# A change to a kernel

A Trainium2 kernel in Tile for eight cores. Each change is traced through the code before it is run; then its result is given, and at the end why.

## The inputs

From the reference program:

~~~python
D_MODEL = 1024
BATCH = 1
SEQ = 2048
DEPTH = 1
SB_HEADS = 8
SB_HEAD_DIM = 64
SB_WIDTH = SB_HEADS * SB_HEAD_DIM
SB_BLOCK = 128
DN_HEADS = 4
DN_HEAD_DIM = 128
DN_WIDTH = DN_HEADS * DN_HEAD_DIM
DN_CHUNK = 64
CONV_WIDTH = 4
MIX_WIDTH = SB_WIDTH + DN_WIDTH
IN_WIDTH = 3 * SB_WIDTH + 4 * DN_WIDTH + 2 * DN_HEADS
D_FF = 4 * D_MODEL
N_MOD = 6
EPS = 1e-6
kernel_name = "stickbreak_gdn_hybrid_adaln"
_drawn_inputs = setup_float32
def setup_float32(seed: int = 0) -> dict:
    key = jax.random.key(0)
    ks = jax.random.split(key, 20)
    f32 = jnp.float32
    x = jax.random.normal(ks[0], (BATCH, SEQ, D_MODEL), f32)
    c = jax.random.normal(ks[1], (BATCH, D_MODEL), f32)
    w_ada = jax.random.normal(ks[2], (DEPTH, D_MODEL, N_MOD * D_MODEL), f32) * (0.5 * D_MODEL ** -0.5)
    b_ada = jax.random.normal(ks[3], (DEPTH, N_MOD * D_MODEL), f32) * 0.01
    norm_mix = 1.0 + 0.02 * jax.random.normal(ks[4], (DEPTH, D_MODEL), f32)
    norm_mlp = 1.0 + 0.02 * jax.random.normal(ks[5], (DEPTH, D_MODEL), f32)
    w_in = jax.random.normal(ks[6], (DEPTH, D_MODEL, IN_WIDTH), f32) * D_MODEL ** -0.5
    sb_q_norm = 1.0 + 0.02 * jax.random.normal(ks[7], (DEPTH, SB_HEAD_DIM), f32)
    sb_k_norm = 1.0 + 0.02 * jax.random.normal(ks[8], (DEPTH, SB_HEAD_DIM), f32)
    conv_w = jax.random.normal(ks[9], (DEPTH, CONV_WIDTH, 3 * DN_WIDTH), f32) * CONV_WIDTH ** -0.5
    a_log = jnp.log(jax.random.uniform(ks[10], (DEPTH, DN_HEADS), f32, 1.0, 16.0))
    dt = jnp.exp(jax.random.uniform(ks[11], (DEPTH, DN_HEADS), f32, np.log(1e-3), np.log(1e-1)))
    dt_bias = dt + jnp.log(-jnp.expm1(-dt))
    dn_out_norm = 1.0 + 0.02 * jax.random.normal(ks[12], (DEPTH, DN_HEAD_DIM), f32)
    w_out = jax.random.normal(ks[13], (DEPTH, MIX_WIDTH, D_MODEL), f32) * MIX_WIDTH ** -0.5
    w_ff1 = jax.random.normal(ks[14], (DEPTH, D_MODEL, D_FF), f32) * D_MODEL ** -0.5
    w_ff2 = jax.random.normal(ks[15], (DEPTH, D_FF, D_MODEL), f32) * D_FF ** -0.5
    return {"x": x, "c": c, "w_ada": w_ada, "b_ada": b_ada, "norm_mix": norm_mix,
            "norm_mlp": norm_mlp, "w_in": w_in, "sb_q_norm": sb_q_norm, "sb_k_norm": sb_k_norm,
            "conv_w": conv_w, "a_log": a_log, "dt_bias": dt_bias, "dn_out_norm": dn_out_norm,
            "w_out": w_out, "w_ff1": w_ff1, "w_ff2": w_ff2}
def setup_float32(seed=0):
    import zlib
    import numpy as np
    out = dict(_drawn_inputs(seed))
    spreads = {}
    factors = {'b_ada': 3.541,
     'norm_mix': 8.0,
     'norm_mlp': 6.284,
     'sb_q_norm': 8.0,
     'sb_k_norm': 8.0,
     'a_log': 3.101,
     'dn_out_norm': 8.0}
    for name, (base, spread) in spreads.items():
        noise = np.random.default_rng([zlib.crc32(name.encode()), seed]).standard_normal(out[name].shape)
        drawn = base * np.exp(spread * noise) if base else spread * noise
        out[name] = __import__('jax').numpy.asarray(drawn.astype(out[name].dtype))
    for name, factor in factors.items():
        out[name] = (out[name] * factor).astype(out[name].dtype)
    return out
def setup_inputs():
    return {k: jnp.asarray(v).astype(jnp.bfloat16) for k, v in setup_float32(0).items()}
~~~

## The kernel

This version passes the check below. Parts that the changes do not touch are left out, as marked.

~~~python
from contextlib import ExitStack
import numpy as np
import ml_dtypes
import concourse.bass as bass
from concourse import mybir
BF = mybir.dt.bfloat16
F32 = mybir.dt.float32
AF = mybir.ActivationFunctionType
OP = mybir.AluOpType
ALL = [list(range(8))]
P = 128
EPS = 1e-6
DBG = None
def input_shard_spec():
    ax = ("core_a", "core_b", "hbm")
    return {"x": (None, ax, None)}
def _consts():
    i = np.arange(P)
    r, c = i[:, None], i[None, :]
    bf = {
        "ident": (r == c),
        "blk64": (r // 64 == c // 64),
# ... lines 23 to 37 left out
def kernel(tc, ins, outs):
    nc = tc.nc
    V, S, G, T_ = nc.vector, nc.scalar, nc.gpsimd, nc.tensor
    pid = nc.partition_id()
# ... lines 42 to 44 left out
    out = outs[0]
    def dbg(name, ap):
        if DBG is not None:
            DBG(nc, name, ap)
# ... lines 49 to 57 left out
    pc = es.enter_context(tc.tile_pool(name="pc", bufs=1))
    psum = es.enter_context(tc.tile_pool(name="psum", bufs=4, space=bass.MemoryType.PSUM))
    def mm(shape, dt=F32):
        return psum.tile(shape, dt, tag="mm", name="mm", bufs=4)
    nacc = [0]
    def acc(shape, dt=F32, s=None):
        if s is None:
            s = nacc[0] % 2
            nacc[0] += 1
        return psum.tile(shape, dt, tag="acc%d" % s, name="acc", bufs=2)
    SY = nc.sync
    xs = pc.tile([P, 2, 1024], BF, name="xs")
    cT = pc.tile([P, 8], BF, name="cT")
    cb = pc.tile([P, len(bn), P], BF, name="cb")
    cf = pc.tile([P, len(fn), P], F32, name="cf")
    pt = pc.tile([P, 4], F32, name="pt")
    bT = pc.tile([P, 6], BF, name="bT")
    nmT = pc.tile([P, 16], BF, name="nmT")
    gq = pc.tile([P, 1], BF, name="gq")
    cw = pc.tile([P, 3, 4], BF, name="cw")
    al = pc.tile([P, 2], BF, name="al")
    gon = pc.tile([P, 1], BF, name="gon")
    mid = ExitStack()
    gd = mid.enter_context(tc.tile_pool(name="gd", bufs=1))
    wk = mid.enter_context(tc.tile_pool(name="wk", bufs=3))
    gb = mid.enter_context(tc.tile_pool(name="gb", bufs=1))
    dr = es.enter_context(tc.tile_pool(name="dr", bufs=1, space=bass.MemoryType.DRAM))
    late = ExitStack()
    ph = late.enter_context(tc.tile_pool(name="ph", bufs=1, side="right"))
    early = ExitStack()
    p0 = early.enter_context(tc.tile_pool(name="p0", bufs=1, side="right"))
    wae = p0.tile([P, 8, 256], BF, name="wae")
    W0 = ph.tile([P, 8, 322], BF, name="W0")
    W1 = ph.tile([P, 8, 384], BF, name="W1")
    onesr = pc.tile([1, 512], BF, name="onesr")
    nc.vector.memset(onesr[:], 1.0)
    ab8 = ph.tile([P, 8, 8], BF, name="ab8")
    B = {k: cb[:, i, :] for i, k in enumerate(bn)}
    FC = {k: cf[:, i, :] for i, k in enumerate(fn)}
    par0, par1 = pt[:, 0:1], pt[:, 1:2]
    wi = ins["w_in"][0, :, :].rearrange("(k p) c -> p k c", p=P)
    wa_v = ins["w_ada"][0, :, :].rearrange("(k p) c -> p k c", p=P)
    def wseg(w, d, s, n):
        SY.dma_start(out=w[:, :, d:d + n], in_=wi[:, :, bass.ds(s, n)], allow_slow_non_contiguous=True)
    SY.dma_start(out=cT[:], in_=ins["c"][0, :].rearrange("(k p) -> p k", p=P), allow_slow_non_contiguous=True)
    SY.dma_start(out=xs[:, 0, :], in_=ins["x"][0, 0:P, :])
    SY.dma_start(out=wae[:], in_=wa_v[:, :, bass.ds(pid * 256, 256)])
    SY.dma_start(out=xs[:, 1, :], in_=ins["x"][0, P:2 * P, :])
    S.preload_act_table_set("natural_log_exp_and_others")
    SY.dma_start(out=cb[:, 0:2, :], in_=cb_d[:, 0:2 * P].rearrange("p (n c) -> p n c", c=P))
    SY.dma_start(out=bT[:, 0:2], in_=ins["b_ada"][0, bass.ds(pid * 256, 256)].rearrange("(k p) -> p k", p=P), allow_slow_non_contiguous=True)
    SY.dma_start(out=nmT[:, 0:8], in_=ins["norm_mix"][0, :].rearrange("(k p) -> p k", p=P), allow_slow_non_contiguous=True)
    wseg(W0, 128, 1024 + pid * 64, 64)
    SY.dma_start(out=ab8[:], in_=wi[:, :, 3584:3592], allow_slow_non_contiguous=True)
    SY.dma_start(out=pt[:], in_=pt_d[bass.ds(pid, 1), :, :].rearrange("a p c -> (a p) c"))
    SY.dma_start(out=gq[0:64, :], in_=ins["sb_q_norm"][0, :].rearrange("(p o) -> p o", o=1))
    SY.dma_start(out=gq[64:128, :], in_=ins["sb_k_norm"][0, :].rearrange("(p o) -> p o", o=1))
# ... lines 115 to 117 left out
    def loads_b():
        for g in (1, 0, 2):
            SY.dma_start(out=cw[:, g, :], in_=ins["conv_w"][0, :, bass.ds(g * 512 + hd * 128, 128)].rearrange("t p -> p t"), allow_slow_non_contiguous=True)
        SY.dma_start(out=al[:, 0:1], in_=ins["a_log"][0:1, bass.ds(hd, 1)].to_broadcast([P, 1]))
        SY.dma_start(out=al[:, 1:2], in_=ins["dt_bias"][0:1, bass.ds(hd, 1)].to_broadcast([P, 1]))
        SY.dma_start(out=cf[:], in_=cf_d[:, :].rearrange("p (n c) -> p n c", c=P))
        SY.dma_start(out=cb[:, 2:, :], in_=cb_d[:, 2 * P:].rearrange("p (n c) -> p n c", c=P))
        for i, g in enumerate((0, 2, 3)):
            wseg(W1, 128 * i, 1536 + 512 * g + hd * 128, 128)
        SY.dma_start(out=gon[:], in_=ins["dn_out_norm"][0, :].rearrange("(p o) -> p o", o=1))
        SY.dma_start(out=bT[:, 2:6], in_=ins["b_ada"][0, bass.ds(2048 + pid * 512, 512)].rearrange("(k p) -> p k", p=P), allow_slow_non_contiguous=True)
        SY.dma_start(out=nmT[:, 8:16], in_=ins["norm_mlp"][0, :].rearrange("(k p) -> p k", p=P), allow_slow_non_contiguous=True)
    epsb = pc.tile([P, 1], F32, name="epsb")
    V.memset(epsb[:], EPS)
    one1 = pc.tile([P, 1], F32, name="one1")
    V.memset(one1[:], 1.0)
    def sigm(o, i):
        V.tensor_scalar(o, i, -1.0, 80.0, OP.mult, OP.min)
        S.activation(o, o, AF.Exp)
        V.tensor_scalar(o, o, 1.0, None, OP.add)
        V.reciprocal(o, o)
    es.enter_context(tc.manual_schedule(engines={mybir.EngineType.Activation}))
    start_order = es.enter_context(ExitStack())
    start_order.enter_context(tc.manual_schedule(engines={mybir.EngineType.Activation, mybir.EngineType.Pool}))
    cs32 = pc.tile([P, 8], F32, name="cs32")
    scv = pc.tile([P, 8], BF, name="scv")
    sigm(cs32[:], cT[:])
    V.tensor_tensor(scv[:], cs32[:], cT[:], OP.mult)
    ss = pc.tile([P, 2], F32, name="ss")
    rx = pc.tile([P, 2], F32, name="rx")
    xn = p0.tile([P, 2, 1024], BF, name="xn")
    for t in range(2):
        S.activation(xn[:, t, :], xs[:, t, :], AF.Square, accum_out=ss[:, t:t + 1])
        S.activation(rx[:, t:t + 1], ss[:, t:t + 1], AF.Ln, bias=epsb[:], scale=1.0 / 1024)
        S.activation(rx[:, t:t + 1], rx[:, t:t + 1], AF.Exp, scale=-0.5)
    def modvec(w, n, b0, nm, pool=None):
        mps = (pool or mm)([P, n])
        for i in range(n):
            for k in range(8):
                T_.matmul(mps[:, i:i + 1], w[:, k, i * P:(i + 1) * P], scv[:, k:k + 1], start=k == 0, stop=k == 7)
        ml_ = pc.tile([P, n], F32, name=nm + "l")
        V.tensor_tensor(ml_[:], mps[:], bT[:, b0:b0 + n], OP.add)
        return ml_, pc.tile([P, 8, n], F32, name=nm)
    mEl, mET = modvec(wae, 2, 0, "mE")
    xTs = []
    for t in range(2):
        V.tensor_scalar(xn[:, t, :], xs[:, t, :], rx[:, t:t + 1], None, OP.mult)
        tp = mm([P, 8, P], BF)
        for k in range(8):
            T_.transpose(tp[:, k, :], xn[:, t, k * P:(k + 1) * P], B["ident"])
        xT = p0.tile([P, 8, P], BF, name="xT%d" % t)
        V.tensor_copy(xT[:, 0:4, :], tp[:, 0:4, :])
        S.activation(xT[:, 4:8, :], tp[:, 4:8, :], AF.Copy)
        xTs.append(xT)
    hT = [ph.tile([P, 8, 8, P], BF, name="hT%d" % t) for t in range(2)]
    with tc.collective(replica_groups=ALL, shared_outs=[mET[:], hT[0][:], hT[1][:]], sems=3, stream="x0") as cc:
        for i, (dst, src) in enumerate(((mET, mEl), (hT[0], xTs[0]), (hT[1], xTs[1]))):
            d = dst[:] if i == 0 else dst[:].rearrange("p r k t -> p r (k t)")
            f = src[:] if i == 0 else src[:].rearrange("p k t -> p (k t)")
            inc = cc.remote_dma_broadcast_einops(d, f, remote_sem=cc.sems[i], repeat="R p f -> S p R f")
            cc.wait_inc(cc.sems[i], inc, acquire=[dst[:]])
    V.tensor_copy(cb[:, 2, 0:1], hT[0][:, 0, 0, 0:1])
    V.tensor_copy(cf[:, 0, 0:1], hT[0][:, 0, 0, 0:1])
    V.tensor_copy(W1[:, 0, 0:1], hT[0][:, 0, 0, 0:1])
    for g in range(3):
        V.tensor_copy(cw[:, g, 0:1], xTs[1][:, 0, 0:1])
    V.tensor_copy(al[:, 0:1], xTs[1][:, 0, 0:1])
    loads_b()
    mE = mET[:].rearrange("p a b -> p (a b)")
    am = pc.tile([P, 16], F32, name="am")
    V.tensor_copy(W0[:, :, 192:193], ab8[:, :, bass.ds(hd, 1)])
    V.tensor_copy(W0[:, :, 193:194], ab8[:, :, bass.ds(hd + 4, 1)])
    start_pe = es.enter_context(ExitStack())
    start_pe.enter_context(tc.manual_schedule(engines={mybir.EngineType.Activation, mybir.EngineType.Pool, mybir.EngineType.PE}))
    dum = acc([P, 512])
    for i in range(16):
        T_.matmul(dum[:], xTs[1][:, i % 8, :], xTs[1][:, 0:4, :], start=True, stop=True)
    shb = pc.tile([P, 8], BF, name="shb")
    V.tensor_copy(shb[:], mE[:, 0:8])
    V.scalar_tensor_tensor(am[:, 0:8], mE[:, 8:16], 1.0, nmT[:, 0:8], OP.add, OP.mult)
    bps = mm([P, 260])
    for k in range(8):
        T_.matmul(bps[0:1, 0:194], shb[:, k:k + 1], W0[:, k, 0:194], start=k == 0, stop=k == 7)
    for k in range(8):
        T_.matmul(bps[:, 256:257], W0[:, k, 194:322], shb[:, k:k + 1], start=k == 0, stop=k == 7)
    brow_ = pc.tile([1, 194], BF, name="brow_")
    V.tensor_copy(brow_[:], bps[0:1, 0:194])
    bcol = pc.tile([P, 4], F32, name="bcol")
    V.tensor_copy(bcol[:, 1:2], bps[:, 256:257])
    for k in range(8):
        if k % 3 == 2:
            S.activation(W0[:, k, :], W0[:, k, :], AF.Copy, scale=am[:, k:k + 1])
        else:
            V.tensor_scalar(W0[:, k, :], W0[:, k, :], am[:, k:k + 1], None, OP.mult)
    def wg(g, k):
        if g == 1:
            return W0[:, k, 194:322]
        i = {0: 0, 2: 1, 3: 2}[g]
        return W1[:, k, 128 * i:128 * i + 128]
# ... lines 217 to 219 left out
            off[q, kb] = o_
            o_ += min(512, 512 * (q + 1) - 128 * kb)
    gqs = pc.tile([P, 1], F32, name="gqs")
    qk = gd.tile([P, 2048], BF, name="qk")
    kz = gd.tile([P, 2048], BF, name="kz", tag="kz")
    G.memset(kz[64:128, :], 0.0)
    qk4 = qk[:].rearrange("p (r t c) -> p r t c", t=2, c=P)
    kz4 = kz[:].rearrange("p (r t c) -> p r t c", t=2, c=P)
    vp = gd.tile([P, 16, P], BF, name="vp")
    ab = gd.tile([P, 16, 2], F32, name="ab")
    diag = gd.tile([P, 3, 4, P], BF, name="diag", tag="diag")
    for g in (1, 0, 2):
        for t in range(4):
            G.tensor_scalar(diag[:, g, t, :], B["ident"], cw[:, g, t:t + 1], None, OP.mult)
    raw = gd.tile([P, 4, 1040], BF, name="raw", tag="raw")
    gz = gd.tile([P, 1024], BF, name="gz")
    sil = gd.tile([P, 3, 1024], BF, name="sil", tag="sil")
    gz4 = gz[:].rearrange("p (s t c) -> p s t c", t=2, c=P)
    def gdn_proj(t, gs):
        for g in gs:
            ps = acc([P, 4, P])
            for k in range(8):
                T_.matmul(ps[:], wg(g, k), hT[t][:, bass.ds(par * 4, 4), k, :],
                          start=k == 0, stop=k == 7)
            if g < 3:
                dst = raw[:, g, 8:1032].rearrange("p (s t c) -> p s t c", t=2, c=P)[:, :, t, :]
            else:
                dst = gz4[:, :, t, :]
            if g != 2:
                V.tensor_scalar(dst, ps[:], bcol[:, g:g + 1], None, OP.add)
            else:
                S.activation(dst, ps[:], AF.Identity, bias=bcol[:, g:g + 1])
    def a_proj(t, g):
        ps = acc([P, 4, P])
        T_.matmul(ps[:], brow_[0:1, 0:P], onesr[0:1, :], start=True, stop=False)
        for k in range(8):
            T_.matmul(ps[:], W0[:, k, 0:P], hT[t][:, 4 * g:4 * g + 4, k, :], start=False, stop=k == 7)
        return ps
    def a_sq(ps):
        sq = wk.tile([P, 512], BF, name="sq", bufs=2)
        S.activation(sq[:], ps[:].rearrange("p a b -> p (a b)"), AF.Square)
        return sq
    def a_fin(ps, sq, t, g):
        s2 = mm([P, 512])
        T_.matmul(s2[:], B["blk64"], sq[:], start=True, stop=True)
        rs = wk.tile([P, 512], F32, name="rs", bufs=2)
        S.activation(rs[:], s2[:], AF.Ln, bias=epsb[:], scale=1.0 / 64)
        S.activation(rs[:], rs[:], AF.Exp, scale=-0.5)
        V.scalar_tensor_tensor(qk4[:, 4 * g:4 * g + 4, t, :], ps[:], gqs[:], rs[:].rearrange("p (a b) -> p a b", a=4), OP.mult, OP.mult)
        nc.sync.dma_start(out=kz4[0:64, 4 * g:4 * g + 4, t, :], in_=qk4[64:128, 4 * g:4 * g + 4, t, :])
    def v_proj(t, g):
        pv = mm([P, 4, 66])
        for j in range(4):
            T_.matmul(pv[:, j, :], onesr[0:1, 0:P], brow_[0:1, 128:194], start=True, stop=False)
            for k in range(8):
                T_.matmul(pv[:, j, :], hT[t][:, 4 * g + j, k, :], W0[:, k, 128:194], start=False, stop=k == 7)
        sl = slice(8 * g + t, 8 * g + t + 7, 2)
        V.tensor_scalar(vp[:, sl, 0:64], pv[:, :, 0:64], par0, None, OP.mult)
        V.tensor_scalar(vp[:, sl, 64:128], pv[:, :, 0:64], par1, None, OP.mult)
        V.tensor_copy(ab[:, sl, :], pv[:, :, 64:66])
    sp = gd.tile([P, 17408], BF, name="sp")
    ztiles = ([(kb, q) for kb in range(15, 3, -1) for q in (3, 2) if kb - 4 * (3 - q) >= 0 for kb in (kb - 4 * (3 - q),)]
              + [(kb, 3) for kb in range(3, -1, -1)] + [(kb, 1) for kb in range(7, -1, -1)] + [(kb, 0) for kb in range(3, -1, -1)])
    def softplus(n):
        for _ in range(n):
            if not ztiles:
                return
            kb, q = ztiles.pop(0)
            c0 = max(128 * kb, 512 * q)
            n = 512 * (q + 1) - c0
            ps = acc([P, 512])
            T_.matmul(ps[:, 0:n], kz[:, 128 * kb:128 * kb + P], qk[:, c0:c0 + n], start=True, stop=True)
            o = off[q, kb]
            S.activation(sp[:, o:o + n], ps[:, 0:n], AF.Softplus)
            if c0 == 128 * kb:
                G.tensor_tensor(sp[:, o:o + P], sp[:, o:o + P], B["strict"], OP.mult)
    def halo(g, pool):
        ps = pool([P, 4])
        for k in range(8):
            T_.matmul(ps[:, 0:3], wg(g, k), hT[1][:, 3, k, 125:128], start=k == 0, stop=k == 7)
        V.tensor_scalar(raw[:, g, 5:8], ps[:, 0:3], bcol[:, g:g + 1], par1, OP.add, OP.mult)
    def conv(g, pool):
        for tt in range(2):
            ps = pool([P, 512])
            for t in range(4):
                T_.matmul(ps[:], diag[:, g, t, :], raw[:, g, 5 + t + 512 * tt:517 + t + 512 * tt], start=t == 0, stop=t == 3)
            S.activation(sil[:, g, 512 * tt:512 * tt + 512], ps[:], AF.Silu)
    lnd = pc.tile([P, 1], F32, name="lnd")
    V.memset(lnd[:], float(-0.5 * np.log(128.0)))
    qn = gb.tile([P, 2, 1024], BF, name="qn")
    def l2(g, pool):
        for tt in range(2):
            cs = slice(512 * tt, 512 * tt + 512)
            sq = wk.tile([P, 512], BF, name="sq", bufs=2)
            V.tensor_tensor(sq[:], sil[:, g, cs], sil[:, g, cs], OP.mult)
            s2 = pool([P, 512])
            T_.matmul(s2[:], B["ones"], sq[:], start=True, stop=True)
            rs = wk.tile([P, 512], F32, name="rs", bufs=2)
            S.activation(rs[:], s2[:], AF.Ln, bias=epsb[:])
            rb = wk.tile([P, 512], BF, name="rb", bufs=2)
            if g == 0:
                S.activation(rb[:], rs[:], AF.Exp, scale=-0.5, bias=lnd[:])
            else:
                S.activation(rb[:], rs[:], AF.Exp, scale=-0.5)
            V.tensor_tensor(qn[:, g, cs], sil[:, g, cs], rb[:], OP.mult)
    NLE = "natural_log_exp_and_others"
    early.close()
    V.tensor_scalar(gqs[0:64, :], gq[0:64, :], 0.125, None, OP.mult)
    V.tensor_copy(gqs[64:128, :], gq[64:128, :])
    gdn_proj(0, (1,))
# ... lines 330 to 335 left out
    gdn_proj(1, (1,))
    halo(1, mm)
    for g in range(2):
        a_fin(pa0[g], sqs[g], 0, g)
    shb2 = pc.tile([P, 8], BF, name="shb2")
    V.tensor_copy(shb2[:], raw[:, 1, 8:16])
    V.tensor_copy(shb2[:], shb[:])
    bps1 = acc([P, 4])
    for g in (0, 2, 3):
        for k in range(8):
# ... lines 346 to 356 left out
    abo = gb.tile([P, 8, 2], F32, name="abo")
    V.tensor_scalar(abo[:], ab[:, 0:8, :], par0, None, OP.mult)
    V.scalar_tensor_tensor(abo[:], ab[:, 8:16, :], par1, abo[:], OP.mult, OP.add)
    alf = gb.tile([P, 2], F32, name="alf")
    S.activation(alf[:], al[:], AF.Copy)
    nea = gb.tile([P, 1], F32, name="nea")
    S.activation(nea[:], alf[:, 0:1], AF.Exp)
    gt = gb.tile([P, 8], F32, name="gt")
    ya = gb.tile([P, 8], F32, name="ya")
    yb = gb.tile([P, 8], F32, name="yb")
# ... lines 367 to 372 left out
    bet = gb.tile([P, 8], F32, name="bet")
# ... lines 374 to 382 left out
    e3 = gb.tile([P, 3, 8], F32, name="e3")
    gcol = gb.tile([P, 8], F32, name="gcol")
# ... lines 385 to 390 left out
    beg = gb.tile([P, 8], F32, name="beg")
    V.tensor_tensor(beg[:], bet[:], eg, OP.mult)
    nbet = gb.tile([P, 8], F32, name="nbet")
    V.tensor_scalar(nbet[:], bet[:], -1.0, None, OP.mult)
    ug = gb.tile([P, 8, P], F32, name="ug", tag="ug")
    idb = gb.tile([P, 8, P], BF, name="idb", tag="idb")
    V.tensor_tensor(ug[:], FC["tri"].unsqueeze(1).to_broadcast([P, 8, P]), gt[:].unsqueeze(2).to_broadcast([P, 8, P]), OP.mult)
    V.tensor_tensor(idb[:], B["ident"].unsqueeze(1).to_broadcast([P, 8, P]), nbet[:].unsqueeze(2).to_broadcast([P, 8, P]), OP.mult)
    dec = gb.tile([P, 8, P], BF, name="dec")
    decb = gb.tile([P, 8, P], BF, name="decb", tag="decb")
    egr = gb.tile([P, 1024], BF, name="egr", tag="egr")
# ... lines 402 to 409 left out
    difa = gb.tile([P, 8, P], F32, name="difa", tag="ug")
# ... lines 411 to 415 left out
    def decay_k():
        for h in range(2):
            hs = slice(4 * h, 4 * h + 4)
            S.activation(dec[:, hs, :], difs[h], AF.Exp)
            brow = mm([P, 4, P])
            for j in range(4):
                T_.matmul(brow[:, j, :], B["ones"], idb[:, 4 * h + j, :], start=True, stop=True)
            V.tensor_tensor(decb[:, hs, :], brow[:], dec[:, hs, :], OP.mult)
            G.tensor_tensor(dec[:, hs, :], dec[:, hs, :], B["incl"].unsqueeze(1).to_broadcast([P, 4, P]), OP.mult)
    def decay_q():
        for h in range(2):
            S.activation(egr[:, 512 * h:512 * h + 512], rpss[h][:].rearrange("p a b -> p (a b)"), AF.Exp)
    a_fin(pa1[1], sqs[1], 1, 1)
    decay_k()
    gdn_proj(1, (2,))
    start_pe.close()
    start_order.close()
    decay_q()
    dbg("qk", qk[:])
    qe = gb.tile([P, 1024], BF, name="qe")
    MT = gb.tile([P, 8, P], BF, name="MT", tag="MT")
    IT = gb.tile([P, 8, P], BF, name="IT")
    for h in range(2):
        hs = slice(4 * h, 4 * h + 4)
        kps = mm([P, 4, P])
        for j in range(4):
            cs = slice((4 * h + j) * P, (4 * h + j + 1) * P)
            T_.matmul(kps[:, j, :], qn[:, 1, cs], qn[:, 1, cs], start=True, stop=True)
        V.tensor_tensor(MT[:, hs, :], kps[:], decb[:, hs, :], OP.mult)
    kbe = gb.tile([P, 8, P], BF, name="kbe", tag="kbe")
    kdc = gb.tile([P, 8, P], BF, name="kdc")
    vb = gb.tile([P, 8, P], BF, name="vb")
    X = gb.tile([P, 8, P], BF, name="X", tag="X")
    Y = gb.tile([P, 8, P], BF, name="Y")
    idB = B["ident"].unsqueeze(1).to_broadcast([P, 4, P])
    for l in range(7):
        sz = 1 << l
        if l:
            levT = B["levT%d" % l].rearrange("p (b w s) -> p b w s", w=2, s=sz)[:, :, 0, :].unsqueeze(1).to_broadcast([P, 4, 64 // sz, sz])
        def cols(a, w):
            return a.rearrange("p n (b w s) -> p n b w s", w=2, s=sz)[:, :, :, w, :]
        def cmp(a):
            return a.rearrange("p n (b s) -> p n b s", s=sz)
        for h in range(2):
# ... lines 460 to 469 left out
            Pm = wk.tile([P, 4, P], BF, name="Pm")
# ... lines 471 to 483 left out
            if l < 6:
                V.tensor_tensor(Xe, Xe, cmp(xp[:]), OP.add)
            V.tensor_tensor(Yo, Yo, cmp(yp[:]), OP.add)
    nwT = gb.tile([P, 8, P], BF, name="nwT", tag="idb")
    for h in range(2):
        hs = slice(4 * h, 4 * h + 4)
        tp = mm([P, 4, P], BF)
        for j in range(4):
            T_.transpose(tp[:, j, :], qn[:, 1, (4 * h + j) * P:(4 * h + j + 1) * P], B["ident"])
        def col(v):
            return v[:, hs].unsqueeze(2).to_broadcast([P, 4, P])
        V.tensor_tensor(kbe[:, hs, :], tp[:], col(beg), OP.mult)
        V.tensor_tensor(kdc[:, hs, :], tp[:], col(ekd), OP.mult)
    for h in range(2):
        wp = mm([P, 4, P])
        for j in range(4):
            T_.matmul(wp[:, j, :], kbe[:, 4 * h + j, :], Y[:, 4 * h + j, :], start=True, stop=True)
        V.tensor_scalar(nwT[:, 4 * h:4 * h + 4, :], wp[:], -1.0, None, OP.mult)
    for g in (0, 3):
        softplus(7)
        gdn_proj(0, (g,))
        if g < 3:
            halo(g, acc)
        softplus(7)
        gdn_proj(1, (g,))
    softplus(100)
    conv(2, acc)
    conv(0, acc)
    S.activation(gz[:], gz[:], AF.Silu)
    V.tensor_scalar(gz[:], gz[:], gon[:], None, OP.mult)
    dbg("sil", sil[:])
    S.preload_act_table_set(NLE)
    l2(0, acc)
    dbg("qn", qn[:])
    for h in range(2):
        hs = slice(4 * h, 4 * h + 4)
        ips = acc([P, 4, P])
        for j in range(4):
            cs = slice((4 * h + j) * P, (4 * h + j + 1) * P)
            T_.matmul(ips[:, j, :], qn[:, 1, cs], qn[:, 0, cs], start=True, stop=True)
        V.tensor_tensor(IT[:, hs, :], ips[:], dec[:, hs, :], OP.mult)
        G.tensor_tensor(qe[:, 512 * h:512 * h + 512], qn[:, 0, 512 * h:512 * h + 512], egr[:, 512 * h:512 * h + 512], OP.mult)
    late.close()
    pwe = es.enter_context(tc.tile_pool(name="pwe", bufs=1, side="right"))
    wal = gb.tile([P, 8, 512], BF, name="wal", tag="snd")
    SY.dma_start(out=wal[:], in_=wa_v[:, :, bass.ds(2048 + pid * 512, 512)])
    w1v = ins["w_ff1"][0, :, :].rearrange("(k p) c -> p k c", p=P)
    w2v = ins["w_ff2"][0, :, :].rearrange("(k p) c -> p k c", p=P)
    mLl, mLT = modvec(wal, 4, 2, "mL", acc)
    with tc.collective(replica_groups=ALL, shared_outs=[mLT[:]], sems=1, stream="m") as cc:
        inc = cc.remote_dma_broadcast_einops(mLT[:], mLl[:], remote_sem=cc.sems[0], repeat="R p f -> S p R f")
        cc.wait_inc(cc.sems[0], inc, acquire=[mLT[:]])
    mL = mLT[:].rearrange("p a b -> p (a b)")
    V.scalar_tensor_tensor(am[:, 8:16], mL[:, 16:24], 1.0, nmT[:, 8:16], OP.add, OP.mult)
    gbc = pwe.tile([P, 2, 1024], F32, name="gbc")
    grow = dr.tile([2, 1024], F32, name="grow")
    for i, base in enumerate((0, 24)):
        SY.dma_start(out=grow[i, :].rearrange("(k p) -> p k", p=P), in_=mL[:, base:base + 8], allow_slow_non_contiguous=True)
    for i in range(2):
        SY.dma_start(out=gbc[:, i, :], in_=grow[i:i + 1, :].to_broadcast([P, 1024]))
    wo = pwe.tile([P, 8, 1024], BF, name="wo")
    SY.dma_start(out=wo[:], in_=ins["w_out"][0, :, :].rearrange("(k p) c -> p k c", p=P))
    NE = 3
    w1 = [pwe.tile([P, 8, 512], BF, name="w1_%d" % i) for i in range(NE)]
    for i in range(NE):
        SY.dma_start(out=w1[i][:], in_=w1v[:, :, 512 * i:512 * i + 512])
    for h in range(2):
        hs = slice(4 * h, 4 * h + 4)
        tp = mm([P, 4, P], BF)
        for j in range(4):
            T_.transpose(tp[:, j, :], sil[:, 2, (4 * h + j) * P:(4 * h + j + 1) * P], B["ident"])
        V.tensor_tensor(vb[:, hs, :], tp[:], bet[:, hs].unsqueeze(2).to_broadcast([P, 4, P]), OP.mult)
    Sf = [gb.tile([P, 2, P], F32, name="Sf%d" % i) for i in range(2)]
    Sb = gd.tile([P, 9, 2, P], BF, name="Sb", tag="raw")
    vn = gd.tile([P, 8, P], BF, name="vn", tag="diag")
    Sall = gb.tile([P, 8, P], F32, name="Sall", tag="ug")
    V.memset(Sf[0][:, 0, :], 0.0)
    V.tensor_copy(Sf[0][:, 1, :], B["ident"])
    V.tensor_copy(Sb[:, 0, :, :], Sf[0][:])
    for n in range(8):
# ... lines 564 to 567 left out
        vt = wk.tile([P, 2, P], BF, name="vt", bufs=2)
# ... lines 569 to 573 left out
    with tc.collective(replica_groups=ALL, shared_outs=[Sall[:]], sems=1, stream="m") as cc:
        inc = cc.remote_dma_broadcast_einops(Sall[:], Sf[0][:, 0, :], remote_sem=cc.sems[0], repeat="R p f -> S p R f")
        cc.wait_inc(cc.sems[0], inc, acquire=[Sall[:]])
    phT = gb.tile([P, 8, P], BF, name="phT", tag="kbe")
    tp = mm([P, 8, P], BF)
# ... lines 579 to 581 left out
    def scan_fix():
        Si = gb.tile([P, P], BF, name="Si")
        V.tensor_scalar(Si[:], Sall[:, bass.ds(hd * 2, 1), :].rearrange("p a c -> p (a c)"), par1, None, OP.mult)
        for h in range(2):
            hs = slice(4 * h, 4 * h + 4)
            fp = mm([P, 4, P])
            for j in range(4):
                T_.matmul(fp[:, j, :], phT[:, 4 * h + j, :], Si[:], start=True, stop=True)
            V.tensor_tensor(Sb[:, hs, 0, :], fp[:], Sb[:, hs, 0, :], OP.add)
        for h in range(2):
            hs = slice(4 * h, 4 * h + 4)
            up = mm([P, 4, P])
            for j in range(4):
                n = 4 * h + j
                T_.matmul(up[:, j, :], Y[:, n, :], vb[:, n, :], start=True, stop=False)
                T_.matmul(up[:, j, :], nwT[:, n, :], Sb[:, n, 0, :], start=False, stop=True)
            V.tensor_copy(vn[:, hs, :], up[:])
    snd = gb.tile([P, 2, 8, 256], BF, name="snd", tag="snd")
    gst = {}
    def gdn_a(h):
        op = mm([P, 4, P])
        for j in range(4):
            n = 4 * h + j
            T_.matmul(op[:, j, :], Sb[:, n, 0, :], qe[:, n * P:(n + 1) * P], start=True, stop=False)
            T_.matmul(op[:, j, :], vn[:, n, :], IT[:, n, :], start=False, stop=True)
        sq = wk.tile([P, 512], BF, name="sq", bufs=2)
        S.activation(sq[:], op[:].rearrange("p a b -> p (a b)"), AF.Square)
        gst[h] = op, sq
    def gdn_b(h):
        op, sq = gst[h]
        s2 = mm([P, 512])
        T_.matmul(s2[:], B["ones"], sq[:], start=True, stop=True)
        rs = wk.tile([P, 512], F32, name="rs", bufs=2)
        S.activation(rs[:], s2[:], AF.Ln, bias=epsb[:], scale=1.0 / 128)
        S.activation(rs[:], rs[:], AF.Exp, scale=-0.5)
        gst[h] = op, rs
    def gdn_c(h):
        op, rs = gst[h]
        V.tensor_tensor(rs[:], rs[:], gz[:, 512 * h:512 * h + 512], OP.mult)
        for d in range(2):
            V.tensor_tensor(snd[:, 1, 4 * d + 2 * h:4 * d + 2 * h + 2, :],
                            op[:].rearrange("p (a b) c -> p a (b c)", a=2),
                            rs[:].rearrange("p (a b) -> p a b", a=2), OP.mult)
    mrg = pc.tile([P, 8, 256], BF, name="mrg")
    x1p = {}
    def a2a(w):
        rcv = gd.tile([P, 8, 256], BF, name="rcv%d" % w, tag=("kz", "raw")[w])
        with tc.collective(replica_groups=ALL, shared_outs=[rcv[:]], sems=1, stream=("x0", "x1")[w]) as cc:
            inc = cc.remote_dma_broadcast_einops(rcv[:], snd[:, w], remote_sem=cc.sems[0], rearrange="R p S f -> S p R f")
            cc.wait_inc(cc.sems[0], inc, acquire=[rcv[:]])
        rv = rcv[:].rearrange("p (a two) f -> p a two f", two=2)
        if w:
            V.tensor_copy(mrg[:, 4:8, :], rv[:, :, bass.ds(hf, 1), :].rearrange("p a o f -> p a (o f)"))
        else:
            V.tensor_copy(mrg[0:64, 0:4, :], rv[0:64, :, 0, :])
            V.tensor_copy(mrg[64:128, 0:4, :], rv[64:128, :, 1, :])
    def warm(l, r, n):
        ps = acc([P, 512])
        for _ in range(n):
            T_.matmul(ps[:], l, r, start=True, stop=True)
    def wout(t, hh, w):
        cs = slice(512 * hh, 512 * hh + 512)
        if w:
            x1p[t, hh] = mm([P, 512])
            T_.matmul(x1p[t, hh][:], B["ident"], xs[:, t, cs], start=True, stop=False)
        for k in range(4):
            T_.matmul(x1p[t, hh][:], mrg[:, 4 * w + k, t * P:(t + 1) * P], wo[:, 4 * w + k, cs], start=False, stop=w == 0 and k == 3)
    order = {0: [(3, kb) for kb in range(15, -1, -1)] + [(0, kb) for kb in range(3, -1, -1)],
             1: [(2, kb) for kb in range(11, -1, -1)] + [(1, kb) for kb in range(7, -1, -1)]}
    def width(q, kb):
        return min(512, 512 * (q + 1) - 128 * kb)
    beta = {}
    e2s = [gb.tile([P, 1024], F32, name="e2a"), gd.tile([P, 1024], F32, name="e2b", tag="sil")]
    bts = [[gb.tile([P, 1024], BF, name="bt0"), gb.tile([P, 1024], BF, name="bt1", tag="MT")],
           [gb.tile([P, 1024], BF, name="bt2", tag="X"), gb.tile([P, 1024], BF, name="bt3", tag="decb")]]
    def beta_pair(s, i):
        if i >= 10:
            return
        (q, ka), (_, kb) = order[s][2 * i], order[s][2 * i + 1]
        na, nb = width(q, ka), width(q, kb)
        o = off[q, ka]
        e2 = e2s[s]
        S.activation(e2[:, 0:na + nb], sp[:, o:o + na + nb], AF.Exp, scale=-1.0)
        bt = bts[s][i % 2]
        G.tensor_scalar(bt[:, 0:na + nb], e2[:, 0:na + nb], -1.0, 1.0, OP.mult, OP.add)
        beta[q, ka], beta[q, kb] = bt[:, 0:na], bt[:, na:na + nb]
    bank = {}
    for s in range(2):
        beta_pair(s, 0)
    for step in range(20):
        if step == 3:
            S.activation(gbc[:, 0, 0:1], gbc[:, 0, 0:1], AF.Copy)
        if 4 <= step < 12:
            k = step - 4
            S.activation(wo[:, k, 0:1], wo[:, k, 0:1], AF.Copy)
            for c in (0, 512):
                V.tensor_tensor(wo[:, k, c:c + 512], wo[:, k, c:c + 512], gbc[:, 0, c:c + 512], OP.mult)
        if step == 12:
            scan_fix()
        if step in (14, 15):
            gdn_a(step - 14)
        if step in (15, 16):
            gdn_b(step - 15)
        if step in (16, 17):
            gdn_c(step - 16)
        if step == 17:
            a2a(1)
        for s in range(2):
            q, kb = order[s][step]
            first, last = kb == 4 * q + 3, kb == 0
            if first:
                bank[q] = (acc([P, 512], s=s), acc([P, 512], s=s))
            Sp, Op = bank[q]
            n = width(q, kb)
# ... lines 696 to 698 left out
            E = wk.tile([P, 512], BF, name="E", bufs=4)
            S.activation(E[:, 0:n], Sp[:, c0:512], AF.Exp)
            if not last:
                T_.matmul(Sp[:, c0:512], B["nrem"], sp[:, o:o + n], start=False, stop=False, skip_group_check=True)
            V.tensor_tensor(E[:, 0:n], E[:, 0:n], beta.pop((q, kb)), OP.mult)
            T_.matmul(Op[:, c0:512], vp[:, kb, :], E[:, 0:n], start=first, stop=last, skip_group_check=True)
            if last:
                V.tensor_copy(snd[:, 0, 2 * q:2 * q + 2, :], Op[:].rearrange("p (a b) -> p a b", a=2))
        beta_pair(step % 2, step // 2 + 1)
    for t in range(2):
        for hh in range(2):
            wout(t, hh, 1)
    a2a(0)
    warm(snd[:, 0, 0, 0:P], snd[:, 0, 0:2, :], 16)
    for t in range(2):
        for hh in range(2):
            wout(t, hh, 0)
    mid.close()
    pf = es.enter_context(tc.tile_pool(name="pf", bufs=1))
    pw = es.enter_context(tc.tile_pool(name="pw", bufs=1, side="right"))
    w1 += [pw.tile([P, 8, 512], BF, name="w1_%d" % i) for i in range(NE, 8)]
    w2 = [pw.tile([P, 4, 1024], BF, name="w2_%d" % i) for i in range(8 - NE)] + [pwe.tile([P, 4, 1024], BF, name="w2_%d" % (8 - NE + i), tag="w1_%d" % i) for i in range(NE)]
# ... lines 721 to 724 left out
    x1 = pf.tile([P, 2, 1024], F32, name="x1")
    h2T = pf.tile([P, 8, 256], BF, name="h2T", tag="h2T")
    s1 = pf.tile([P, 2, 4], F32, name="s1")
    for t in range(2):
        xb = pf.tile([P, 1024], BF, name="xb", bufs=2)
        jk = pf.tile([P, 1024], BF, name="jk")
        for hh in range(2):
            cs = slice(512 * hh, 512 * hh + 512)
            S.activation(jk[:, cs], x1p[t, hh][:], AF.Square, accum_out=s1[:, t, hh:hh + 1])
            V.tensor_copy(xb[:, cs], x1p[t, hh][:])
        V.tensor_tensor(s1[:, t, 2:3], s1[:, t, 0:1], s1[:, t, 1:2], OP.add)
        S.activation(s1[:, t, 2:3], s1[:, t, 2:3], AF.Ln, bias=epsb[:], scale=1.0 / 1024)
        S.activation(s1[:, t, 3:4], s1[:, t, 2:3], AF.Exp, scale=-0.5)
        dg = pf.tile([P, P], BF, name="dg", bufs=2)
        V.tensor_scalar(dg[:], B["ident"], s1[:, t, 3:4], None, OP.mult)
        for hh in range(2):
            tp = acc([P, 4, P])
            for k in range(4):
                T_.matmul(tp[:, k, :], xb[:, (4 * hh + k) * P:(4 * hh + k + 1) * P], dg[:], start=True, stop=True)
            for k in range(4):
                kk = 4 * hh + k
                if k == 3:
                    S.activation(h2T[:, kk, t * P:(t + 1) * P], tp[:, k, :], AF.Identity, bias=mL[:, 8 + kk:9 + kk], scale=am[:, 8 + kk:9 + kk])
                else:
                    V.tensor_scalar(h2T[:, kk, t * P:(t + 1) * P], tp[:, k, :], am[:, 8 + kk:9 + kk], mL[:, 8 + kk:9 + kk], OP.mult, OP.add)
        if t == 0:
            warm(xb[:, 0:P], xb[:, 0:512], 0)
    for t in range(2):
        for hh in range(2):
            S.activation(x1[:, t, 512 * hh:512 * hh + 512], x1p[t, hh][:], AF.Copy)
    dbg("x1", x1[:])
    h1 = pf.tile([P, 32, 256], BF, name="h1")
    for f in range(0, 32, 2):
        ps = acc([P, 2, 256])
        for j in range(2):
            for k in range(8):
                T_.matmul(ps[:, j, :], w1[(f + j) // 4][:, k, ((f + j) % 4) * P:((f + j) % 4 + 1) * P], h2T[:, k, :], start=k == 0, stop=k == 7)
        S.activation(h1[:, f:f + 2, :], ps[:], AF.Relu)
        V.tensor_tensor(h1[:, f:f + 2, :], h1[:, f:f + 2, :], h1[:, f:f + 2, :], OP.mult)
    y = pf.tile([P, 2, 1024], BF, name="y")
    for n_, (t, c, n) in enumerate(((0, 0, 512), (0, 512, 512), (1, 0, 512), (1, 512, 256), (1, 768, 256))):
        cs = slice(c, c + n)
        ps = mm([P, 512])
        for f in range(32):
            T_.matmul(ps[:, 0:n], h1[:, f, t * P:(t + 1) * P], w2[f // 4][:, f % 4, cs], start=f == 0, stop=f == 31)
        yt = pf.tile([P, 512], F32, name="yt", bufs=2)
        V.tensor_tensor(yt[:, 0:n], ps[:, 0:n], gbc[:, 1, cs], OP.mult)
        V.tensor_tensor(y[:, t, cs], yt[:, 0:n], x1[:, t, cs], OP.add)
        ya_ = pf.tile([P, 8, n], BF, name="yall%d" % n_, tag="ya%d" % (n_ % 2) if n_ < 4 else "h2T")
        with tc.collective(replica_groups=ALL, shared_outs=[ya_[:]], sems=1, stream="x%d" % (n_ % 2)) as cc:
            inc = cc.remote_dma_broadcast_einops(ya_[:], y[:, t, cs], remote_sem=cc.sems[0], repeat="R p f -> S p R f")
            cc.wait_inc(cc.sems[0], inc, acquire=[ya_[:]])
        nc.sync.dma_start(out=out[0, :, :].rearrange("(r t p) c -> p r t c", t=2, p=P)[:, :, t, cs], in_=ya_[:])
    es.close()
~~~

## The check

Each version is built for the chip and then run in the instruction-level simulator with its race detector on. The run must end, and the outputs must be finite and agree with the reference within bounds. A version can fail by a data race, a semaphore race, a deadlock, NaN or inf, wrong values, a read of memory that it has not written, or a refusal by the build. The simulator fills memory that was never written with NaN and refuses most reads of bytes that still belong to an earlier tile. Tile gives a tile its slot at its first write; tiles of one tag take their slots in the order in which the code first writes them, while other ready work may be reordered; a deadlock over slots is found when the kernel is built.

## Change 1, to the kernel above

~~~diff
--- before.py
+++ after.py
@@ -84,9 +84,7 @@
     dr = es.enter_context(tc.tile_pool(name="dr", bufs=1, space=bass.MemoryType.DRAM))
     late = ExitStack()
     ph = late.enter_context(tc.tile_pool(name="ph", bufs=1, side="right"))
-    early = ExitStack()
-    p0 = early.enter_context(tc.tile_pool(name="p0", bufs=1, side="right"))
-    wae = p0.tile([P, 8, 256], BF, name="wae")
+    wae = gd.tile([P, 8, 256], BF, name="wae", tag="sil")
     W0 = ph.tile([P, 8, 322], BF, name="W0")
     W1 = ph.tile([P, 8, 384], BF, name="W1")
     onesr = pc.tile([1, 512], BF, name="onesr")
@@ -145,7 +143,7 @@
     V.tensor_tensor(scv[:], cs32[:], cT[:], OP.mult)
     ss = pc.tile([P, 2], F32, name="ss")
     rx = pc.tile([P, 2], F32, name="rx")
-    xn = p0.tile([P, 2, 1024], BF, name="xn")
+    xn = gb.tile([P, 2, 1024], BF, name="xn", tag="ug")
     for t in range(2):
         S.activation(xn[:, t, :], xs[:, t, :], AF.Square, accum_out=ss[:, t:t + 1])
         S.activation(rx[:, t:t + 1], ss[:, t:t + 1], AF.Ln, bias=epsb[:], scale=1.0 / 1024)
@@ -165,7 +163,7 @@
         tp = mm([P, 8, P], BF)
         for k in range(8):
             T_.transpose(tp[:, k, :], xn[:, t, k * P:(k + 1) * P], B["ident"])
-        xT = p0.tile([P, 8, P], BF, name="xT%d" % t)
+        xT = gb.tile([P, 8, P], BF, name="xT%d" % t, tag=("MT", "X")[t])
         V.tensor_copy(xT[:, 0:4, :], tp[:, 0:4, :])
         S.activation(xT[:, 4:8, :], tp[:, 4:8, :], AF.Copy)
         xTs.append(xT)
@@ -183,6 +181,8 @@
         V.tensor_copy(cw[:, g, 0:1], xTs[1][:, 0, 0:1])
     V.tensor_copy(al[:, 0:1], xTs[1][:, 0, 0:1])
     loads_b()
+    wal = gb.tile([P, 8, 512], BF, name="wal", tag="snd")
+    SY.dma_start(out=wal[:], in_=wa_v[:, :, bass.ds(2048 + pid * 512, 512)])
     mE = mET[:].rearrange("p a b -> p (a b)")
     am = pc.tile([P, 16], F32, name="am")
     V.tensor_copy(W0[:, :, 192:193], ab8[:, :, bass.ds(hd, 1)])
@@ -323,7 +323,6 @@
                 S.activation(rb[:], rs[:], AF.Exp, scale=-0.5)
             V.tensor_tensor(qn[:, g, cs], sil[:, g, cs], rb[:], OP.mult)
     NLE = "natural_log_exp_and_others"
-    early.close()
     V.tensor_scalar(gqs[0:64, :], gq[0:64, :], 0.125, None, OP.mult)
     V.tensor_copy(gqs[64:128, :], gq[64:128, :])
     gdn_proj(0, (1,))
@@ -428,7 +427,11 @@
     a_fin(pa1[1], sqs[1], 1, 1)
     decay_k()
     gdn_proj(1, (2,))
+    mLl, mLT = modvec(wal, 4, 2, "mL", acc)
     start_pe.close()
+    with tc.collective(replica_groups=ALL, shared_outs=[mLT[:]], sems=1, stream="m") as cc:
+        inc = cc.remote_dma_broadcast_einops(mLT[:], mLl[:], remote_sem=cc.sems[0], repeat="R p f -> S p R f")
+        cc.wait_inc(cc.sems[0], inc, acquire=[mLT[:]])
     start_order.close()
     decay_q()
     dbg("qk", qk[:])
@@ -499,7 +502,25 @@
         for j in range(4):
             T_.matmul(wp[:, j, :], kbe[:, 4 * h + j, :], Y[:, 4 * h + j, :], start=True, stop=True)
         V.tensor_scalar(nwT[:, 4 * h:4 * h + 4, :], wp[:], -1.0, None, OP.mult)
+    mrow = pc.tile([P, 4, 1024], BF, name="mrow")
+    def modrows():
+        mLs = pc.tile([P, 32], F32, name="mLs")
+        mLb = pc.tile([P, 32], BF, name="mLb")
+        mTs = pc.tile([32, P], BF, name="mTs")
+        S.activation(mLs[:], mLT[:].rearrange("p a b -> p (a b)"), AF.Copy)
+        V.tensor_copy(mLb[:, 0:8], mLs[:, 0:8])
+        V.tensor_copy(mLb[:, 8:16], mLs[:, 24:32])
+        V.scalar_tensor_tensor(mLb[:, 16:24], mLs[:, 16:24], 1.0, nmT[:, 8:16], OP.add, OP.mult)
+        V.tensor_copy(mLb[:, 24:32], mLs[:, 8:16])
+        mps = acc([32, P], BF)
+        T_.transpose(mps[:], mLb[:], B["ident"])
+        V.tensor_copy(mTs[:], mps[:])
+        grow = dr.tile([32, P], BF, name="grow")
+        SY.dma_start(out=grow[:], in_=mTs[:])
+        SY.dma_start(out=mrow[:].rearrange("p a b -> p (a b)"), in_=grow[:].rearrange("a b -> (a b)").unsqueeze(0).to_broadcast([P, 4096]))
     for g in (0, 3):
+        if g == 3:
+            modrows()
         softplus(7)
         gdn_proj(0, (g,))
         if g < 3:
@@ -513,34 +534,10 @@
     V.tensor_scalar(gz[:], gz[:], gon[:], None, OP.mult)
     dbg("sil", sil[:])
     S.preload_act_table_set(NLE)
-    l2(0, acc)
-    dbg("qn", qn[:])
-    for h in range(2):
-        hs = slice(4 * h, 4 * h + 4)
-        ips = acc([P, 4, P])
-        for j in range(4):
-            cs = slice((4 * h + j) * P, (4 * h + j + 1) * P)
-            T_.matmul(ips[:, j, :], qn[:, 1, cs], qn[:, 0, cs], start=True, stop=True)
-        V.tensor_tensor(IT[:, hs, :], ips[:], dec[:, hs, :], OP.mult)
-        G.tensor_tensor(qe[:, 512 * h:512 * h + 512], qn[:, 0, 512 * h:512 * h + 512], egr[:, 512 * h:512 * h + 512], OP.mult)
     late.close()
     pwe = es.enter_context(tc.tile_pool(name="pwe", bufs=1, side="right"))
-    wal = gb.tile([P, 8, 512], BF, name="wal", tag="snd")
-    SY.dma_start(out=wal[:], in_=wa_v[:, :, bass.ds(2048 + pid * 512, 512)])
     w1v = ins["w_ff1"][0, :, :].rearrange("(k p) c -> p k c", p=P)
     w2v = ins["w_ff2"][0, :, :].rearrange("(k p) c -> p k c", p=P)
-    mLl, mLT = modvec(wal, 4, 2, "mL", acc)
-    with tc.collective(replica_groups=ALL, shared_outs=[mLT[:]], sems=1, stream="m") as cc:
-        inc = cc.remote_dma_broadcast_einops(mLT[:], mLl[:], remote_sem=cc.sems[0], repeat="R p f -> S p R f")
-        cc.wait_inc(cc.sems[0], inc, acquire=[mLT[:]])
-    mL = mLT[:].rearrange("p a b -> p (a b)")
-    V.scalar_tensor_tensor(am[:, 8:16], mL[:, 16:24], 1.0, nmT[:, 8:16], OP.add, OP.mult)
-    gbc = pwe.tile([P, 2, 1024], F32, name="gbc")
-    grow = dr.tile([2, 1024], F32, name="grow")
-    for i, base in enumerate((0, 24)):
-        SY.dma_start(out=grow[i, :].rearrange("(k p) -> p k", p=P), in_=mL[:, base:base + 8], allow_slow_non_contiguous=True)
-    for i in range(2):
-        SY.dma_start(out=gbc[:, i, :], in_=grow[i:i + 1, :].to_broadcast([P, 1024]))
     wo = pwe.tile([P, 8, 1024], BF, name="wo")
     SY.dma_start(out=wo[:], in_=ins["w_out"][0, :, :].rearrange("(k p) c -> p k c", p=P))
     NE = 3
@@ -622,6 +619,16 @@
             V.tensor_tensor(snd[:, 1, 4 * d + 2 * h:4 * d + 2 * h + 2, :],
                             op[:].rearrange("p (a b) c -> p a (b c)", a=2),
                             rs[:].rearrange("p (a b) -> p a b", a=2), OP.mult)
+    def gdn_q():
+        l2(0, mm)
+        for h in range(2):
+            hs = slice(4 * h, 4 * h + 4)
+            ips = mm([P, 4, P])
+            for j in range(4):
+                cs = slice((4 * h + j) * P, (4 * h + j + 1) * P)
+                T_.matmul(ips[:, j, :], qn[:, 1, cs], qn[:, 0, cs], start=True, stop=True)
+            V.tensor_tensor(IT[:, hs, :], ips[:], dec[:, hs, :], OP.mult)
+            G.tensor_tensor(qe[:, 512 * h:512 * h + 512], qn[:, 0, 512 * h:512 * h + 512], egr[:, 512 * h:512 * h + 512], OP.mult)
     mrg = pc.tile([P, 8, 256], BF, name="mrg")
     x1p = {}
     def a2a(w):
@@ -669,22 +676,21 @@
     for s in range(2):
         beta_pair(s, 0)
     for step in range(20):
-        if step == 3:
-            S.activation(gbc[:, 0, 0:1], gbc[:, 0, 0:1], AF.Copy)
-        if 4 <= step < 12:
-            k = step - 4
+        if 3 <= step < 11:
+            k = step - 3
             S.activation(wo[:, k, 0:1], wo[:, k, 0:1], AF.Copy)
             for c in (0, 512):
-                V.tensor_tensor(wo[:, k, c:c + 512], wo[:, k, c:c + 512], gbc[:, 0, c:c + 512], OP.mult)
+                V.tensor_tensor(wo[:, k, c:c + 512], wo[:, k, c:c + 512], mrow[:, 0, c:c + 512], OP.mult)
+        if step == 4:
+            gdn_q()
         if step == 12:
             scan_fix()
+        if step in (13, 14):
+            gdn_a(step - 13)
         if step in (14, 15):
-            gdn_a(step - 14)
-        if step in (15, 16):
-            gdn_b(step - 15)
-        if step in (16, 17):
-            gdn_c(step - 16)
-        if step == 17:
+            gdn_b(step - 14)
+            gdn_c(step - 14)
+        if step == 15:
             a2a(1)
         for s in range(2):
             q, kb = order[s][step]
@@ -709,7 +715,7 @@
         for hh in range(2):
             wout(t, hh, 1)
     a2a(0)
-    warm(snd[:, 0, 0, 0:P], snd[:, 0, 0:2, :], 16)
+    warm(snd[:, 0, 0, 0:P], snd[:, 0, 0:2, :], 8)
     for t in range(2):
         for hh in range(2):
             wout(t, hh, 0)
@@ -725,30 +731,37 @@
     x1 = pf.tile([P, 2, 1024], F32, name="x1")
     h2T = pf.tile([P, 8, 256], BF, name="h2T", tag="h2T")
     s1 = pf.tile([P, 2, 4], F32, name="s1")
-    for t in range(2):
-        xb = pf.tile([P, 1024], BF, name="xb", bufs=2)
-        jk = pf.tile([P, 1024], BF, name="jk")
+    xbs = [pf.tile([P, 1024], BF, name="xb%d" % t) for t in range(2)]
+    jk = pf.tile([P, 1024], BF, name="jk")
+    dgs = [pf.tile([P, P], BF, name="dg%d" % t) for t in range(2)]
+    def n2a(t):
         for hh in range(2):
             cs = slice(512 * hh, 512 * hh + 512)
             S.activation(jk[:, cs], x1p[t, hh][:], AF.Square, accum_out=s1[:, t, hh:hh + 1])
-            V.tensor_copy(xb[:, cs], x1p[t, hh][:])
+            V.tensor_tensor(xbs[t][:, cs], x1p[t, hh][:], mrow[:, 2, cs], OP.mult)
+    def n2b(t):
         V.tensor_tensor(s1[:, t, 2:3], s1[:, t, 0:1], s1[:, t, 1:2], OP.add)
         S.activation(s1[:, t, 2:3], s1[:, t, 2:3], AF.Ln, bias=epsb[:], scale=1.0 / 1024)
         S.activation(s1[:, t, 3:4], s1[:, t, 2:3], AF.Exp, scale=-0.5)
-        dg = pf.tile([P, P], BF, name="dg", bufs=2)
-        V.tensor_scalar(dg[:], B["ident"], s1[:, t, 3:4], None, OP.mult)
+        V.tensor_scalar(dgs[t][:], B["ident"], s1[:, t, 3:4], None, OP.mult)
+    def n2c(t):
         for hh in range(2):
             tp = acc([P, 4, P])
             for k in range(4):
-                T_.matmul(tp[:, k, :], xb[:, (4 * hh + k) * P:(4 * hh + k + 1) * P], dg[:], start=True, stop=True)
-            for k in range(4):
-                kk = 4 * hh + k
-                if k == 3:
-                    S.activation(h2T[:, kk, t * P:(t + 1) * P], tp[:, k, :], AF.Identity, bias=mL[:, 8 + kk:9 + kk], scale=am[:, 8 + kk:9 + kk])
-                else:
-                    V.tensor_scalar(h2T[:, kk, t * P:(t + 1) * P], tp[:, k, :], am[:, 8 + kk:9 + kk], mL[:, 8 + kk:9 + kk], OP.mult, OP.add)
-        if t == 0:
-            warm(xb[:, 0:P], xb[:, 0:512], 0)
+                c = (4 * hh + k) * P
+                T_.matmul(tp[:, k, :], mrow[0:1, 3, c:c + P], onesr[0:1, 0:P], start=True, stop=False)
+                T_.matmul(tp[:, k, :], xbs[t][:, c:c + P], dgs[t][:], start=False, stop=True)
+            o = h2T[:, 4 * hh:4 * hh + 4, t * P:(t + 1) * P]
+            if hh:
+                S.activation(o, tp[:], AF.Copy)
+            else:
+                V.tensor_copy(o, tp[:])
+    n2a(0)
+    n2b(0)
+    n2a(1)
+    n2b(1)
+    n2c(0)
+    n2c(1)
     for t in range(2):
         for hh in range(2):
             S.activation(x1[:, t, 512 * hh:512 * hh + 512], x1p[t, hh][:], AF.Copy)
@@ -768,7 +781,7 @@
         for f in range(32):
             T_.matmul(ps[:, 0:n], h1[:, f, t * P:(t + 1) * P], w2[f // 4][:, f % 4, cs], start=f == 0, stop=f == 31)
         yt = pf.tile([P, 512], F32, name="yt", bufs=2)
-        V.tensor_tensor(yt[:, 0:n], ps[:, 0:n], gbc[:, 1, cs], OP.mult)
+        V.tensor_tensor(yt[:, 0:n], ps[:, 0:n], mrow[:, 1, cs], OP.mult)
         V.tensor_tensor(y[:, t, cs], yt[:, 0:n], x1[:, t, cs], OP.add)
         ya_ = pf.tile([P, 8, n], BF, name="yall%d" % n_, tag="ya%d" % (n_ % 2) if n_ < 4 else "h2T")
         with tc.collective(replica_groups=ALL, shared_outs=[ya_[:]], sems=1, stream="x%d" % (n_ % 2)) as cc:
~~~

### Trace

1. Hunks in order.
 - Pool `p0` goes away; `wae` moves to `gd` with tag "sil", `xn` to `gb` tag "ug", `xT0`/`xT1` to `gb` tags "MT"/"X".
 - The load of `wal` (tag "snd") moves up to just after `loads_b()`.
 - `early.close()` is removed.
 - `modvec(wal, ...)` and the "m" collective move up to just after `gdn_proj(1, (2,))`.
 - New `mrow` [P,4,1024] BF, and `modrows()` with `mLs`, `mLb`, `mTs` and a DRAM tile `grow` [32,P].
 - `l2(0)` and the `IT`/`qe` block leave the place before `late.close()`; `gbc` and `mL` are removed.
 - They come back as `gdn_q()`, using `mm`, called at step 4 of the loop.
 - The loop reads `mrow[:, 0]`, and `gdn_a/b/c` and `a2a(1)` run earlier.
 - The warm count becomes 8; norm 2 is split into `n2a/n2b/n2c`; the final multiply reads `mrow[:, 1]`.

2. Tag "sil", first tile. `wae` is 8*256*2 = 4096 bytes and `sil` is 3*1024*2 = 6144, so the slot does not grow. `wae` is written by its DMA and read only by `modvec(wae, 2, 0, "mE")`, which precedes every `conv`. Does anything read `wae` after `sil` begins? No printed line does, so the pair wae to sil closes.

3. Tags "ug", "MT", "X". `xn` is 4096 bytes, as is `ug` (8*128*4). The last reader of `xn` is the transpose loop, well ahead of the write of `ug`. `xT0` and `xT1` are 2048 bytes, as are `MT` and `X`. Readers of `xT1` are the broadcast, the small copies into `cw` and `al`, and the 16 `dum` matmuls; all are emitted before `MT` and `X` are written. The order `xT1`, `X`, `bt2` holds. Nothing here waits backwards.

4. Tag "snd". `wal` is 8*512*2 = 8192 bytes and `snd` is 2*8*256*2 = 8192. `wal` is read by 32 matmuls in `modvec(wal, 4, 2, "mL", acc)`, before `start_pe.close()`. `snd` is first written inside the loop by `gdn_c` or an `Op` copy. Closed by that order.

5. `modrows`. `mLT` viewed as "p (a b)" has 8*4 = 32 columns, core-major, as `mE` is used with two. Core r holds columns 512r to 512r+511 past 2048, so column 4r+i is chunk 4r+i of four 1024-wide vectors. Columns 0:8 are the mix gate, 8:16 the shift, 16:24 the scale and 24:32 the last gate. The old code took gates at bases 0 and 24, scale at 16:24, and shift at 8+kk. `mLb` puts the gates at rows 0 and 1, the scale at row 2 and the shift at row 3. The transpose of [128,32] gives [32,128], and row 8a+b of `grow` flattens to a*1024 + b*128 + p, which matches `mrow[:, a, :]`. Values and names agree.

6. The norm. `xbs` holds x1 times row 2; the matmul with `dgs[t]` (diagonal of 1/rms) gives the transposed normalised product. The K=1 matmul with `mrow[0:1, 3, c:c+P]` as stationary and ones as moving adds the shift to each partition. Each k region opens with `start=True` and finishes before the next opens, so clearing the bank's written-bits does not hurt a finished region, since the Trainium skill's PSUM page says only bits are cleared. This is correct.

7. `gdn_q` at step 4. It calls `l2(0, mm)`, which holds `V.tensor_tensor(sq[:], sil[:, g, cs], sil[:, g, cs], OP.mult)` and at its end `V.tensor_tensor(qn[:, g, cs], sil[:, g, cs], rb[:], OP.mult)`. So `sil[:, 0, :]` is now read inside the loop. Which tiles share that slot? `e2s = [gb.tile([P, 1024], F32, name="e2a"), gd.tile([P, 1024], F32, name="e2b", tag="sil")]` is unchanged, and `gd` has `bufs=1`. So `e2b` needs the one slot that `sil` holds.

8. When is `e2b` first written? The lines ahead of the loop are `for s in range(2): beta_pair(s, 0)`. For s = 1, i = 0: (q, ka) = (2, 11), (2, 10), widths min(512, 1536-1408) = 128 and 256, so `S.activation(e2[:, 0:384], sp[...], AF.Exp, scale=-1.0)` writes `e2b`. That is before step 0. The loop then writes it again: `beta_pair(1, 1)` at the end of step 1 and `beta_pair(1, 2)` at the end of step 3. All three precede step 4.

9. Can the scheduler put step 4's reads of `sil` ahead of the write of `e2b`? The release of `sil` depends on all its accessors, the last being the final multiply of `l2` at tt = 1. That multiply needs `rb`, written by `S.activation(rb[:], rs[:], AF.Exp, ...)`, after `S.activation(rs[:], s2[:], AF.Ln, ...)`. These are Activation instructions emitted at step 4. `es.enter_context(tc.manual_schedule(engines={mybir.EngineType.Activation}))` stays open until `es.close()`; only `start_order` and `start_pe` are closed. So Activation keeps the code's order, and the `e2b` Exp of `beta_pair(1, 0)` stands ahead of the `Ln` and `Exp` of `l2`.

10. The cycle: the `e2b` Exp waits for the slot of `sil`; the slot waits for the multiply into `qn`; the multiply waits for `rb` on Activation; `rb` stands behind the `e2b` Exp. With one buffer there is no second slot. In the old code `l2(0, acc)` ran before `late.close()`, and the `vb` transposes of `sil[:, 2]` also precede the loop, so every reader of `sil` came before `e2b`. The move breaks this.

11. Remaining places. The IT and `qe` writes come at step 4 and `gdn_a` reads them at 13, so that order holds. The `mm` tag has 4 slots; the four `x1p` tiles are taken after the loop, past `gdn_q`'s use. `bt1`, `bt2` and `bt3` take "MT", "X" and "decb", none of which `gdn_q` reads. Closing `late` before `l2(0)` is harmless: `l2` uses `wk` and `gb` tiles, not `ph`.

12. Weighing. Addresses, values and shapes of the new modulation path hold. The slot "sil" forms a wait cycle on every schedule that keeps Activation in code order, which the printed context enforces. A cycle over slots is met while building, before any simulated read could fault. The forecast is a deadlock over the slot of `sil`/`e2b`.

Verdict before the run: it deadlocks (chance of passing: 4 in 100).

### Result

The version deadlocked.

~~~text
concourse.bass_interp.DeadlockException: Deadlock detected!
Tile rcv1_1818 (needed by I-1820, InstRemoteDMABroadcastHostgenTriggerAnt from kernel.py::636) is waiting for a slot of tag 'raw' of pool 'gd' (bufs=1); all of that tag's slots are held by Sb_1369.
Tile e2b_1465 (needed by I-1472, InstActivation from kernel.py::671) is waiting for a slot of tag 'sil' of pool 'gd' (bufs=1); all of that tag's slots are held by sil_332.
Tile w2_5_1968 (needed by I-1981, InstDMACopy from kernel.py::730) is waiting for a slot of tag 'w1_0' of pool 'pwe' (bufs=1); all of that tag's slots are held by w1_0_1349.
Tile w2_6_1969 (needed by I-1982, InstDMACopy from kernel.py::730) is waiting for a slot of tag 'w1_1' of pool 'pwe' (bufs=1); all of that tag's slots are held by w1_1_1350.
Tile w2_7_1970 (needed by I-1983, InstDMACopy from kernel.py::730) is waiting for a slot of tag 'w1_2' of pool 'pwe' (bufs=1); all of that tag's slots are held by w1_2_1351.
If the tiles on a line above must be live at the same time, raise bufs= for their tag or give some of them another tag.
Core 0, ins I-1473, InstTensorScalarPtr from kernel.py::673 deadlocked waiting for instruction I-1472, InstActivation from kernel.py::671 to complete in instruction I-1473
Core 0, ins I-1478, InstActivation from kernel.py::706 deadlocked waiting for instruction I-1472, InstActivation from kernel.py::671 to start in instruction I-1478
Core 0, ins I-1479, InstMatmult from kernel.py::708 deadlocked waiting for instruction I-1478, InstActivation from kernel.py::706 to complete in instruction I-1479
Core 0, ins I-1480, InstTensorTensor from kernel.py::709 deadlocked waiting for instruction I-1478, InstActivation from kernel.py::706 to complete in instruction I-1480
Core 0, ins I-1481, InstMatmult from kernel.py::710 deadlocked waiting for instruction I-1480, InstTensorTensor from kernel.py::709 to complete in instruction I-1481
[cut]
~~~

## Trying a fix

Steps 7 to 10 found it: e2b_1465, needed by Activation I-1472, waits for the bufs=1 slot of sil_332, whose readers now include `gdn_q` at step 4. No other printed slot repeats this. Sharing `e2a` keeps the move and adds no bytes, unlike a separate 4096-byte tile.

~~~diff
--- before.py
+++ after.py
@@ -659,5 +659,5 @@
         return min(512, 512 * (q + 1) - 128 * kb)
     beta = {}
-    e2s = [gb.tile([P, 1024], F32, name="e2a"), gd.tile([P, 1024], F32, name="e2b", tag="sil")]
+    e2s = [gb.tile([P, 1024], F32, name="e2a")] * 2
     bts = [[gb.tile([P, 1024], BF, name="bt0"), gb.tile([P, 1024], BF, name="bt1", tag="MT")],
            [gb.tile([P, 1024], BF, name="bt2", tag="X"), gb.tile([P, 1024], BF, name="bt3", tag="decb")]]
~~~

With no later tile on tag "sil", `gdn_q` may read it at step 4. Each Exp into the shared `e2a` waits only for the Pool read of an earlier `beta_pair`, so those waits point backwards; widths stay at most 1024. `Sb` is then released after `gdn_a`, before `rcv1`. The main risks are that left-out lines reuse "egr", that `mrow` strains the space total, and that the untested bf16 modulation path misses its bounds. Chance of passing: 83 in 100.

The patched version passed the check.

The pass confirms that `e2b` in the slot of "sil" was the fault, and that all fits; the patched version was not run on a chip. The patch cures the fault and keeps the whole change. It gives up an overlap: one `e2a` makes each Exp after the first wait for the Pool read of the other sequence's pair. A separate 4096-byte tile was not tried. "waits only for the Pool read" is too narrow: the Exp also waits for the writes of `sp`.

## Why change 1 failed

The rule comes from the message and the code: a tag with `bufs=1` holds one tile, and its slot frees only after the tile's last accessor. The next tile's first write must therefore not stand ahead of any accessor of the old tile, or of anything that one waits for, on an engine kept in code order.

Before the change, `l2(0, acc)` and the transposes of `sil[:, 2]` all preceded the first `beta_pair`.

On a chip. The build stops while the instructions are being ordered, so no program exists and nothing reaches a chip.

The trace in hindsight. The forecast was right, and by the real cause. Steps 7 to 10 decided it, and they hold.

Recounted: (2, 11) and (2, 10) are 128 and 256 wide, 384 together; `wal` and `snd` are 8192 bytes each; `wae` is 4096 and `sil` 6144; `modvec(wal, ...)` has 4 × 8 = 32 matmuls. The first write of `X` is in left-out lines, but it follows the line that makes `X`, so step 3 holds.

The message confirms the tile, the tag and the holder. It does not show the `l2` link, which rests on the code. The patched version passes with the modulation rows, the `wal` move, the norm and `gdn_q` at step 4 unchanged, so steps 2 to 6 and 11 are borne out for the check.

To carry over. When a block is moved later, list the tiles it reads, and for each one in a `bufs=1` tag find the first write of the next tile of that tag; if that write now precedes the moved reads, or an instruction they wait for, on an engine kept in code order, the slot wait closes a cycle.
